# A change to a kernel

A Trainium2 kernel in raw Bass. Each change is traced through the code before it is run; then its result is given, and at the end why.

## The inputs

From the reference program:

~~~python
D_MODEL = 1024
BATCH = 1
SEQ = 256
DEPTH = 2
D_CONV = 256
CONV_WIDTH = 3
D_SSM = 256
SSM_GROUP = 16
N_SSM_GROUPS = D_SSM // SSM_GROUP
SSM_STATE = 64
DT_MIN = 1e-3
DT_MAX = 1e-1
N_Q_HEADS = 8
N_KV_HEADS = 2
HEAD_DIM = 64
D_ATTN = N_Q_HEADS * HEAD_DIM
D_KV = N_KV_HEADS * HEAD_DIM
WINDOW = 128
BLOCK = 128
N_BRANCH = 3
D_FF = 2816
ALPHA = (2 * DEPTH) ** 0.25
BETA = (8 * DEPTH) ** -0.25
LN_EPS = 1e-5
D_IN = 3 * D_CONV + D_SSM + D_ATTN + 2 * D_KV + N_BRANCH * D_MODEL
kernel_name = 'hybrid_gated_conv_s5_swa_macaron_deepnorm'
~~~

The reference program's inputs, by name, type and shape:

~~~text
x: float32 [1, 256, 1024]
ffn1_w_gate: float32 [2, 1024, 2816]
ffn1_w_up: float32 [2, 1024, 2816]
ffn1_w_down: float32 [2, 2816, 1024]
ln1_g: float32 [2, 1024]
ln1_b: float32 [2, 1024]
w_in: float32 [2, 1024, 4864]
conv_w: float32 [2, 3, 256]
conv_b: float32 [2, 256]
ssm_a_re: float32 [2, 16, 64]
ssm_a_im: float32 [2, 16, 64]
ssm_log_dt: float32 [2, 16]
ssm_b_re: float32 [2, 16, 64, 16]
ssm_b_im: float32 [2, 16, 64, 16]
ssm_c_re: float32 [2, 16, 16, 64]
ssm_c_im: float32 [2, 16, 16, 64]
ssm_d: float32 [2, 256]
ssm_w_glu: float32 [2, 256, 256]
attn_sinks: float32 [2, 8]
w_br_conv: float32 [2, 256, 1024]
w_br_ssm: float32 [2, 256, 1024]
w_br_attn: float32 [2, 512, 1024]
w_out: float32 [2, 1024, 1024]
ln2_g: float32 [2, 1024]
ln2_b: float32 [2, 1024]
ffn2_w_gate: float32 [2, 1024, 2816]
ffn2_w_up: float32 [2, 1024, 2816]
ffn2_w_down: float32 [2, 2816, 1024]
ln3_g: float32 [2, 1024]
ln3_b: float32 [2, 1024]
~~~

## The kernel

This version passes the check below. Parts that the changes do not touch are left out, as marked.

~~~python
import math
from contextlib import ExitStack
import concourse.bass as bass
from concourse import mybir
F32 = mybir.dt.float32
F32R = mybir.dt.float32r
BF16 = mybir.dt.bfloat16
ALU = mybir.AluOpType
ACT = mybir.ActivationFunctionType
AX = mybir.AxisListType
P = 128
DEPTH, D, SEQ, DFF = 2, 1024, 256, 2816
KC = D // P
NT = SEQ // P
ALPHA = (2 * DEPTH) ** 0.25
EPS = 1e-5
UPPER_FIRST = (4, 5, 6, 7, 0, 1, 2, 3)
SLOTS = 3
CHUNK = 2048
STEPS = DFF // 256
FFN_CHUNKS = 3 * STEPS
PROJ_CHUNKS = 19
MIX_CHUNKS = PROJ_CHUNKS + 8
LAYER_CHUNKS = 2 * FFN_CHUNKS + MIX_CHUNKS
# ... lines 25 to 27 left out
BRANCH = (19, 20, 21, 23)
OUT = (22, 24, 25, 26)
BRANCH_BANKS = ((0, 1, 2), (4, 5, 6), (7, 4, 5), (4, 5, 6))
OFF_B, OFF_C, OFF_H, OFF_U, OFF_Q, OFF_K, OFF_G = 0, 256, 512, 768, 1024, 1536, 1792
HD, HEADS = 64, 8
STATE_TILES = 8
MASKED = -3.0e38
TWO_PI_A = 6.28125
TWO_PI_B = 1.934051513671875e-3
TWO_PI = 2 * math.pi
TWO_PI_C = TWO_PI - TWO_PI_A - TWO_PI_B
ROUND = 1.5 * 2.0 ** 23
DMAS = [1] * LAYER_CHUNKS
# ... lines 41 to 44 left out
LANDED = [16 * sum(DMAS[_j] for _j in range(_k % SLOTS, _k + 1, SLOTS)) for _k in range(LAYER_CHUNKS)]
LANDED_LAYER = [16 * sum(DMAS[_s::SLOTS]) for _s in range(SLOTS)]
N_LN = 96
ROW_ARE, ROW_AIM, ROW_DT, ROW_CW, ROW_CB, ROW_D, N_SMALL = 0, 16, 32, 48, 60, 64, 68
POOL_LINKS, DVE_LINKS = 76, 59
class Events:
    def __init__(self, sem, layer, before=0, unit=1):
        self.sem, self.layer, self.before, self.unit = sem, layer, before, unit
    def at(self, l, n):
        return l * (self.layer * self.unit) + (n + self.before) * self.unit
class Chain:
    def __init__(self, layer):
        self.layer, self.n, self.base = layer, 0, 0
    def enter(self, l):
        self.before = self.n
        self.base = l * self.layer
    def leave(self):
        assert self.n - self.before == self.layer, (self.n - self.before, self.layer)
    def next(self):
        self.n += 1
        return self.base + self.n
def trunk(nc, x, ffn1_w_gate, ffn1_w_up, ffn1_w_down, ln1_g, ln1_b, w_in, conv_w, conv_b,
# ... lines 67 to 70 left out
    with ctx:
        def sb(name, shape, dt=F32):
            return ctx.enter_context(nc.sbuf_tensor(name, shape, dt))
        def overlay(first, second):
            size = [sum(4 * math.prod(shape[1:]) for _, shape, _ in s) for s in (first, second)]
            held, brief = (second, first) if size[1] >= size[0] else (first, second)
            with ExitStack() as own:
                over = [own.enter_context(nc.sbuf_tensor(*a)) for a in brief]
            kept = [sb(*a) for a in held]
            return over + kept if held is second else kept + over
# ... lines 81 to 84 left out
        ax = sb("ax", [P, NT, D])
        gates, res, xTf, gb = overlay(
            [("gates", [P, 3, KC, SEQ], F32)],
            [("res", [P, NT, D], F32), ("xTf", [P, KC, SEQ], F32), ("gb", [P, 2, D], F32)])
# ... lines 89 to 126 left out
        ln_cur = sb("ln_cur", [P, 6, KC])
# ... lines 128 to 133 left out
        zero_b = sb("zero_b", [P, 512], BF16)
        powers = sb("powers", [P, 2])
        mhalf, alpha = powers[:, 0:1], powers[:, 1:2]
        ps = ctx.enter_context(nc.psum_tensor("ps", [P, 8, 512], F32))
        acc = ps[:, 0:4, :].rearrange("p (t h) n -> p t h n", t=NT)
        def sem(name):
            return ctx.enter_context(nc.semaphore(name))
        x_landed, small_landed, out_stored = sem("x_landed"), sem("small_landed"), sem("out_stored")
        landed = [sem(f"landed{s}") for s in range(SLOTS)]
        layer_landed = Events(sem("layer_landed"), 7, unit=16)
        glu_landed = Events(sem("glu_landed"), 1, unit=16)
        zeros_made = Events(sem("zeros_made"), 1)
        gb_landed = Events(sem("gb_landed"), 6, unit=16)
        consts_made = sem("consts_made")
        rows_made, pro_tp, pro_small = (
            sem("rows_made"), sem("pro_tp"), sem("pro_small"))
# ... lines 150 to 153 left out
        h_made = Events(sem("h_made"), 2 * STEPS)
        h_hi = Events(sem("h_hi"), 2 * STEPS)
        h_lo = Events(sem("h_lo"), 2 * STEPS)
        res_made = Events(sem("res_made"), 3 * NT)
        var_made = Events(sem("var_made"), 3 * NT)
        rstd_made = Events(sem("rstd_made"), 3 * NT)
        xn_made = Events(sem("xn_made"), 3 * 3)
        tp_made = Events(sem("tp_made"), 3 * NT, before=NT)
        tp_upper = Events(sem("tp_upper"), 3, before=1)
        xTf_dve = Events(sem("xTf_dve"), 3, before=NT)
        xTf_act = Events(sem("xTf_act"), 3 * NT, before=NT)
        x_hi = Events(sem("x_hi"), 3 * 3, before=3)
        x_lo = Events(sem("x_lo"), 3 * 3, before=3)
        x_made = Events(sem("x_made"), 3 * NT)
        acc_done = Events(sem("acc_done"), 3 * 2)
        ax_made = Events(sem("ax_made"), 3 * NT, before=NT)
        in_made = Events(sem("in_made"), 1)
# ... lines 171 to 215 left out
        dve_chain, pool_chain = sem("dve_chain"), sem("pool_chain")
        def cols(slot):
            return slot[:, :].rearrange("p (c n) -> p c n", c=KC)
        def wide(slot):
            return slot[:, :].rearrange("p (c n) -> p c n", c=2)
        block = ctx.enter_context(nc.Block())
        @block.sync
        def _(sp):
            sp.dma_start(res[:, :, :], x[0].rearrange("(t p) d -> p t d", p=P)).then_inc(x_landed, 16)
            sp.sem_inc(lo_made.sem, SLOTS)
            sp.sem_inc(used.sem, SLOTS)
            def load(l, k, parts, slot=None):
                slot = k % SLOTS if slot is None else slot
                sp.wait_ge(lo_made.sem, lo_made.at(l, k - SLOTS + 1))
                sp.sem_inc(carried, 1)
                for dst, src in parts(raw[slot]):
                    sp.dma_start(dst, src).then_inc(landed[slot], 16)
            def at_layer(w, l):
                return w[bass.ds(l, 1)].rearrange("a r n -> (a r) n")
            def columns(w, l, c0):
                return lambda r: [(cols(r), at_layer(w, l).rearrange("(c p) n -> p c n", p=P)[:, :, bass.ds(c0, 256)])]
            def rows(w, l, r0):
                return lambda r: [(wide(r), at_layer(w, l)[bass.ds(r0, 256)].rearrange("(c p) n -> p c n", p=P))]
            def load_norm(l, g, b):
                for n, v in enumerate((g, b)):
                    sp.dma_start(gb[:, n, :], v[bass.ds(l, 1)].to_broadcast([P, D])).then_inc(gb_landed.sem, 16)
            def load_ffn(l, f, w_gate, w_up, w_down, after_two, after_step, before_last):
                k0 = FFN0[f]
                load(l, k0, columns(w_gate, l, 0))
                load(l, k0 + 1, columns(w_up, l, 0))
                after_two()
                load(l, k0 + 2, columns(w_gate, l, 256))
                load(l, k0 + 3, columns(w_up, l, 256))
                load(l, k0 + 4, rows(w_down, l, 0))
                after_step()
                with sp.Fori(2, STEPS) as i:
                    load(l, k0 + i * 3 - 1, columns(w_gate, l, i * 256), 2)
                    load(l, k0 + i * 3, columns(w_up, l, i * 256), 0)
                    load(l, k0 + i * 3 + 1, rows(w_down, l, i * 256 - 256), 1)
                before_last()
                load(l, k0 + FFN_CHUNKS - 1, rows(w_down, l, DFF - 256))
            def q_columns(l, a):
                def parts(r):
                    src = at_layer(w_in, l).rearrange("(c p) n -> p c n", p=P)
                    for m in range(2):
                        for hf in range(2):
                            c0, to = OFF_Q + (4 * hf + 2 * a + m) * HD, (2 * m + hf) * HD
                            yield cols(r)[:, :, to:to + HD], src[:, :, c0:c0 + HD]
                return parts
            def branch_columns(l, j):
                def parts(r):
                    n = slice(256 * j, 256 * j + 256)
                    yield cols(r)[:, 0:2, :], at_layer(w_br_conv, l).rearrange("(c p) n -> p c n", p=P)[:, :, n]
                    yield cols(r)[:, 2:4, :], at_layer(w_br_ssm, l).rearrange("(c p) n -> p c n", p=P)[:, :, n]
                    for hf in range(2):
                        src = at_layer(w_br_attn, l)[hf * 256:hf * 256 + 256]
                        yield cols(r)[hf * HD:hf * HD + HD, 4:8, :], src.rearrange("(m p) n -> p m n", p=HD)[:, :, n]
                return parts
            with sp.Fori(0, DEPTH) as l:
# ... lines 275 to 286 left out
                def nothing():
                    pass
# ... lines 289 to 302 left out
                def norm2():
                    sp.wait_ge(sum_made.sem, sum_made.at(l, 4))
                    load_norm(l, ln2_g, ln2_b)
                def norm3():
                    sp.wait_ge(ax_made.sem, ax_made.at(l, 2 * NT))
                    load_norm(l, ln3_g, ln3_b)
                load_ffn(l, 1, ffn2_w_gate, ffn2_w_up, ffn2_w_down, norm2, nothing, norm3)
            for t in range(NT):
                sp.wait_ge(x_made.sem, x_made.at(DEPTH - 1, 2 * NT + t + 1))
                sp.dma_start(out[0, t * P:t * P + P, :], res[:, t, :]).then_inc(out_stored, 16)
            sp.wait_ge(out_stored, 16 * NT)
        @block.tensor
        def _(pe):
            mm = nc.tensor.matmul
            def take(l, k):
                pe.wait_ge(lo_made.sem, lo_made.at(l, k + 1))
            def project(slot, bank, l=None, fresh=None):
                h, w = cols(w_hi[slot]), cols(w_lo[slot])
                for m in range(2):
                    o = ps[:, bank, m * SEQ:m * SEQ + SEQ]
                    for i, c in enumerate(UPPER_FIRST):
                        if fresh is not None and m == 0 and c in (4, 0):
                            pe.wait_ge(x_lo.sem, x_lo.at(l, 3 * fresh - (1 if c else 0)))
                        n = slice(m * P, m * P + P)
                        mm(o, h[:, c, n], xT[:, c, 0, :], start=i == 0, stop=False)
                        mm(o, h[:, c, n], xT[:, c, 1, :], start=False, stop=False)
                        last = mm(o, w[:, c, n], xT[:, c, 0, :], start=False, stop=i == KC - 1)
                last.then_inc(used.sem, 1)
            def accumulate(slot, buf, start=False, stop=False, tiles=range(NT), halves=((0, 1),)):
                h, w = wide(w_hi[slot]), wide(w_lo[slot])
                for t in tiles:
# ... lines 334 to 341 left out
                        if half == (0,):
                            last.then_inc(acc_done.sem, 1)
                return last
            def transposes(l, norm, t, src, fresh=True):
                b = 6 - 2 * t
                for c in UPPER_FIRST:
                    if fresh and c == 4:
                        pe.wait_ge(xn_made.sem, xn_made.at(l, norm * 3 + t + 1))
                    elif fresh and t and c == 0:
                        pe.wait_ge(xn_made.sem, xn_made.at(l, norm * 3 + 3))
                    last = nc.tensor.transpose(ps[:, b + c // 4, (c % 4) * P:(c % 4) * P + P],
                                               src[:, t, c * P:c * P + P], ident[:, :])
                    if t and c == KC - 1:
                        last.then_inc(tp_upper.sem, 1)
                last.then_inc(tp_made.sem, 1)
            def open_acc(l, n):
                pe.wait_ge(res_made.sem, res_made.at(l, n))
                for t in range(NT):
                    for h in range(2):
                        mm(acc[:, t, h, :], zero_b[:, 0:P], zero_b[:, :], start=True, stop=False,
                           skip_group_check=True)
            def ffn(l, f, norm):
                k0, s0 = FFN0[f], f * STEPS
                take(l, k0)
                project(0, 4, l, norm)
                take(l, k0 + 1)
                project(1, 5)
                def step(i):
                    take(l, k0 + i * 3 - 1)
                    pe.wait_ge(silu_made.sem, silu_made.at(l, s0 + i))
                    project(2, 4)
                    take(l, k0 + i * 3)
                    pe.wait_ge(h_made.sem, h_made.at(l, s0 + i))
                    project(0, 5)
                    take(l, k0 + i * 3 + 1)
                    pe.wait_ge(h_lo.sem, h_lo.at(l, s0 + i))
                with pe.Fori(1, STEPS - 1) as i:
                    step(i)
                    accumulate(1, 0).then_inc(used.sem, 1)
                step(STEPS - 1)
                accumulate(1, 0, tiles=(0,))
                take(l, k0 + FFN_CHUNKS - 1)
                pe.wait_ge(h_lo.sem, h_lo.at(l, s0 + STEPS))
                accumulate(2, 1, stop=True, tiles=(0,)).then_inc(acc_done.sem, 1)
                accumulate(1, 0, tiles=(1,)).then_inc(used.sem, 1)
                accumulate(2, 1, stop=True, tiles=(1,), halves=((0,), (1,))).then_inc(used.sem, 1)
            def norm_transposes(l, norm):
                for t in range(NT):
                    transposes(l, norm, t, res)
            pe.wait_ge(x_landed, 16)
            pe.wait_ge(consts_made, 1)
            for t in range(NT):
                transposes(0, 0, t, res, fresh=False)
            pe.wait_ge(rows_made, 1)
            pe.wait_ge(small_landed, 16 * 12)
            nc.tensor.transpose(ps[:, 0, 0:N_LN], ln_rows, ident[0:N_LN, 0:N_LN])
            nc.tensor.transpose(ps[:, 0, P:P + N_SMALL], small_rows, ident[0:N_SMALL, 0:N_SMALL]).then_inc(pro_tp, 1)
            pe.wait_ge(pro_small, 1)
            for t in range(NT):
                for h in range(2):
                    mm(acc[:, t, h, :], zero_b[:, 0:P], zero_b[:, :], start=True, stop=False, skip_group_check=True)
            with pe.Fori(0, DEPTH) as l:
                ffn(l, 0, 0)
                norm_transposes(l, 0)
                def chunk(k):
                    take(l, MIX0 + k)
                    if k >= 2:
                        pe.wait_ge(proj_read.sem, proj_read.at(l, k - 1))
                    if k != KV:
                        project((MIX0 + k) % SLOTS, 4 + k % 2)
# ... lines 412 to 425 left out
                def input_states(q):
                    if q >= 1:
                        pe.wait_ge(bu_made.sem, bu_made.at(l, q))
                    for t in range(2 * q, 2 * q + 2):
                        for ri in range(2):
                            last = mm(ps[:, t % 2, ri * SEQ:ri * SEQ + SEQ], bTz[:, t, ri, :], uT[:, t // 4, :],
                                      start=True, stop=True)
                    last.then_inc(bu_done.sem, 1)
# ... lines 434 to 550 left out
                def output(j, tiles=range(NT), halves=((0, 1),)):
                    k = MIX0 + OUT[j]
                    take(l, k)
                    pe.wait_ge(sum_lo.sem, sum_lo.at(l, j + 1))
                    return accumulate(k % SLOTS, j % 2, start=j == 0, stop=j == 3, tiles=tiles, halves=halves)
# ... lines 556 to 566 left out
                norm_transposes(l, 1)
                open_acc(l, 2 * NT)
                ffn(l, 1, 2)
                norm_transposes(l, 2)
                open_acc(l, 3 * NT)
        @block.scalar
        def _(sc_):
            act_ = nc.scalar.activation
            def split(l, k, slot=None, land=None):
                s = k % SLOTS if slot is None else slot
                n = LANDED[k] if land is None else land
                sc_.wait_ge(landed[s], l * LANDED_LAYER[s] + n)
                sc_.wait_ge(used.sem, used.at(l, k - SLOTS + 1))
                nc.scalar.copy(w_hi[s][:, :], raw[s][:, :]).then_inc(hi_made.sem, 1)
            def silu(l, n, k):
                sc_.wait_ge(used.sem, used.at(l, k + 1))
                act_(act[:, :, :], ps[:, 4, :].rearrange("p (m t) -> p m t", m=2), ACT.Silu).then_inc(silu_made.sem, 1)
            def hidden_hi(l, n, k, buf=0):
                sc_.wait_ge(h_made.sem, h_made.at(l, n))
                sc_.wait_ge(used.sem, used.at(l, k + 1))
                nc.scalar.copy(rows_hi[:, buf], hid[:, :, :]).then_inc(h_hi.sem, 1)
            def discretise(l):
                sc_.wait_ge(in_made.sem, in_made.at(l, 1))
                act_(sc[:, 0, :], in_cur[:, 2, :], ACT.Exp).then_inc(state_act.sem, 1)
                sc_.wait_ge(state_dve.sem, state_dve.at(l, 1))
                act_(st_cur[:, 0], sc[:, 1, :], ACT.Exp).then_inc(state_act.sem, 1)
                sc_.wait_ge(state_dve.sem, state_dve.at(l, 2))
                act_(st_cur[:, 2], sc[:, 2, :], ACT.Sin).then_inc(state_act.sem, 1)
                act_(sc[:, 3, :], sc[:, 2, :], ACT.Sin, scale=0.5).then_inc(state_act.sem, 1)
            def ffn(l, f, ahead):
                k0, s0 = FFN0[f], f * STEPS
                if not ahead:
                    split(l, k0)
                    split(l, k0 + 1)
                split(l, k0 + 2)
                silu(l, 1, k0)
                split(l, k0 + 3)
                def step(i, last):
                    hidden_hi(l, s0 + i, k0 + i * 3 - 2)
                    split(l, k0 + i * 3 + 1, 1, LANDED[k0 + 1] + i * 16)
                    silu(l, i + 1, k0 + i * 3 - 1)
                    split(l, k0 + i * 3 + 2, 2, LANDED[k0 + 2] + i * 16)
                    if not last:
                        split(l, k0 + i * 3 + 3, 0, LANDED[k0] + i * 16 + 16)
                step(1, False)
                if not f:
                    discretise(l)
                with sc_.Fori(2, STEPS - 1) as i:
                    step(i, False)
                step(STEPS - 1, True)
                hidden_hi(l, s0 + STEPS, k0 + FFN_CHUNKS - 3, 1)
            def x_split(ks, t):
                tok = slice(t * P, t * P + P)
                nc.scalar.copy(xT[:, ks, 0, tok], xTf[:, ks, tok]).then_inc(x_hi.sem, 1)
            def norm(l, n0, norm_):
                for t in range(NT):
                    n = norm_ * NT + t + 1
                    if t:
                        sc_.wait_ge(tp_upper.sem, tp_upper.at(l, norm_ + 1))
                    else:
                        sc_.wait_ge(tp_made.sem, tp_made.at(l, n))
                    for c in range(4 * t, KC):
                        last = act_(xTf[:, c, t * P:t * P + P], ps[:, 6 - 2 * t + c // 4, (c % 4) * P:(c % 4 + 1) * P],
                                    ACT.Identity, scale=ln_cur[:, 2 * norm_, c:c + 1],
                                    bias=ln_cur[:, 2 * norm_ + 1, c:c + 1])
                    last.then_inc(xTf_act.sem, 1)
                    sc_.wait_ge(xTf_act.sem, xTf_act.at(l, n))
                    x_split(slice(4 * t, KC), t)
                sc_.wait_ge(xTf_dve.sem, xTf_dve.at(l, norm_ + 1))
                x_split(slice(0, 4), 1)
            dma = nc.scalar.dma_start
            dma(dt_rows[:, :], ssm_log_dt.rearrange("l (t g) -> (l t) g", g=2)).then_inc(small_landed, 16)
            for row, v in ((ROW_ARE, ssm_a_re), (ROW_AIM, ssm_a_im)):
                dma(small_rows[row:row + 16, :],
                    v.rearrange("l (t g) s -> (l t) (g s)", g=2)).then_inc(small_landed, 16)
            dma(small_rows[ROW_CW:ROW_CW + 12, :],
                conv_w.rearrange("l w (c p) -> (l w c) p", p=P)).then_inc(small_landed, 16)
            for row, v in ((ROW_CB, conv_b), (ROW_D, ssm_d)):
                dma(small_rows[row:row + 4, :], v.rearrange("l (c p) -> (l c) p", p=P)).then_inc(small_landed, 16)
            for n, v in enumerate((ln1_g, ln1_b, ln2_g, ln2_b, ln3_g, ln3_b)):
                dma(ln_rows[16 * n:16 * n + 16, :], v.rearrange("l (c p) -> (l c) p", p=P)).then_inc(small_landed, 16)
            for t in range(NT):
                if t:
                    sc_.wait_ge(tp_upper.sem, tp_upper.at(0, 0))
                else:
                    sc_.wait_ge(tp_made.sem, tp_made.at(0, 1 - NT))
                nc.scalar.copy(xTf[:, 4:KC, t * P:t * P + P],
                               ps[:, 7 - 2 * t, :].rearrange("p (c n) -> p c n", c=4)).then_inc(xTf_act.sem, 1)
                if t == 0:
                    sc_.wait_ge(xTf_dve.sem, xTf_dve.at(0, 1 - NT))
                sc_.wait_ge(xTf_act.sem, xTf_act.at(0, t + 1 - NT))
                x_split(slice(4 * t, KC), t)
            sc_.wait_ge(xTf_dve.sem, xTf_dve.at(0, 0))
            x_split(slice(0, 4), 1)
            with sc_.Fori(0, DEPTH) as l:
                ffn(l, 0, False)
                split(l, MIX0)
                split(l, MIX0 + 1)
                norm(l, 0, 0)
                def bank(k):
                    return ps[:, 4 + k % 2, :]
                def read(k, dst):
                    sc_.wait_ge(used.sem, used.at(l, MIX0 + k + 1))
                    nc.scalar.copy(dst, bank(k).rearrange("p (m t) -> p m t", m=2)).then_inc(proj_read.sem, 1)
                def gate(k):
                    sc_.wait_ge(used.sem, used.at(l, MIX0 + k + 1))
                    g = k - GATE0
                    act_(gates[:, g // 4, 2 * (g % 4):2 * (g % 4) + 2, :], bank(k).rearrange("p (m t) -> p m t", m=2),
                         ACT.Sigmoid).then_inc(proj_read.sem, 1)
                def states(q):
                    sc_.wait_ge(bu_done.sem, bu_done.at(l, q + 1))
                    if q:
                        sc_.wait_ge(xre_made.sem, xre_made.at(l, q))
                        sc_.wait_ge(xim_made.sem, xim_made.at(l, q))
                    nc.scalar.copy(bu[:, :, :, :], ps[:, 0:2, :].rearrange("p b (r t) -> p b r t", r=2)
                                   ).then_inc(bu_made.sem, 1)
                def probs_out(g0, n):
                    for g in range(g0, g0 + n):
                        sc_.wait_ge(pT_done.sem, pT_done.at(l, g + 1))
                        i = 4 * (g - g0)
                        nc.scalar.copy(probsT[:, i:i + 4, :], ps[:, 6 + g % 2, :].rearrange("p (c n) -> p c n", c=4)
                                       ).then_inc(pT_made.sem, 1)
                def attn_hi(n, blk):
                    sc_.wait_ge(pv_done.sem, pv_done.at(l, n))
                    nc.scalar.copy(y_attn[:, :, 0, blk * P:blk * P + P], ps[:, 3, :].rearrange("p (m q) -> p m q", m=4)
                                   ).then_inc(ya_hi.sem, 1)
# ... lines 693 to 775 left out
                def sum_hi_(j):
                    sc_.wait_ge(sum_made.sem, sum_made.at(l, j + 1))
                    if j >= 2:
                        sc_.wait_ge(used.sem, used.at(l, MIX0 + OUT[j - 2] + 1))
                    nc.scalar.copy(rows_hi[:, j % 2], hid[:, :, :]).then_inc(sum_hi.sem, 1)
                split(l, MIX0 + 22)
                sum_hi_(0)
# ... lines 783 to 790 left out
                split(l, FFN0[1] + 1)
                norm(l, 0, 1)
                ffn(l, 1, True)
                norm(l, 0, 2)
        @block.gpsimd
        def _(pool):
            links = Chain(POOL_LINKS)
            tt, memset = nc.gpsimd.tensor_tensor, nc.gpsimd.memset
            for tile in (ident[:, :], mask[:, :], zero_b[:, :], kz[:, :, :], vz[:, :, :, :],
                         cTz[:, :, :, :], cv_z[:, :, :]):
                memset(tile, 0.0).then_inc(pool_chain, 1)
                pool.wait_ge(pool_chain, links.next())
            memset(mhalf[:, :], -0.5).then_inc(pool_chain, 1)
            pool.wait_ge(pool_chain, links.next())
            nc.gpsimd.affine_select(out=ident[:, :], in_=ident[:, :], compare_op=ALU.not_equal, fill=1.0,
                                    base=0, pattern=[[-1, P]], channel_multiplier=1).then_inc(pool_chain, 1)
            pool.wait_ge(pool_chain, links.next())
            nc.gpsimd.affine_select(out=mask[:, :], in_=mask[:, :], compare_op=ALU.is_ge, fill=MASKED,
                                    base=-1, pattern=[[1, 2 * P]], channel_multiplier=-1).then_inc(pool_chain, 1)
            pool.wait_ge(pool_chain, links.next())
            nc.gpsimd.affine_select(out=mask[:, :], in_=mask[:, :], compare_op=ALU.is_ge, fill=MASKED,
                                    base=P, pattern=[[-1, 2 * P]], channel_multiplier=1).then_inc(pool_chain, 1)
            pool.wait_ge(pool_chain, links.next())
            pool.sem_inc(consts_made, 1)
            pool.wait_ge(x_landed, 16)
            memset(alpha[:, :], ALPHA).then_inc(pool_chain, 1)
            pool.wait_ge(pool_chain, links.next())
            for t in range(NT):
                nc.gpsimd.tensor_scalar(ax[:, t, :], res[:, t, :], ALPHA, None, ALU.mult).then_inc(ax_made.sem, 1)
            def norm(l, norm_):
                for t in range(NT):
                    pool.wait_ge(var_made.sem, var_made.at(l, norm_ * NT + t + 1))
                    tt(rstd[:, t:t + 1], veps[:, t:t + 1], mhalf[:, :], ALU.pow).then_inc(rstd_made.sem, 1)
                pool.wait_ge(gb_landed.sem, gb_landed.at(l, 2 * norm_ + 2))
                for t in range(NT):
                    pool.wait_ge(tp_made.sem, tp_made.at(l, norm_ * NT + t + 1))
                    tt(res[:, t, :], res[:, t, :], gb[:, 0, :], ALU.mult).then_inc(pool_chain, 1)
                    pool.wait_ge(pool_chain, links.next())
                    tt(res[:, t, :], res[:, t, :], gb[:, 1, :], ALU.add).then_inc(x_made.sem, 1)
                for t in range(NT):
                    pool.wait_ge(x_made.sem, x_made.at(l, norm_ * NT + t + 1))
                    tt(ax[:, t, :], res[:, t, :], alpha[:, :].to_broadcast([P, D]), ALU.mult).then_inc(ax_made.sem, 1)
            with pool.Fori(0, DEPTH) as l:
                links.enter(l)
                pool.wait_ge(cur_made.sem, cur_made.at(l, 1))
                n = 1
                while n < SEQ:
                    k = min(STATE_TILES, 512 // n)
                    for t in range(0, STATE_TILES, k):
# ... lines 840 to 854 left out
                        pool.wait_ge(pool_chain, links.next())
                        tt(rot_s[:, tl, n:2 * n], t0, t1, ALU.add).then_inc(pool_chain, 1)
                        pool.wait_ge(pool_chain, links.next())
                    n *= 2
                pool.sem_inc(rot_made.sem, 1)
                norm(l, 0)
                def turn_in(q):
                    tl = slice(2 * q, 2 * q + 2)
                    pool.wait_ge(bu_made.sem, bu_made.at(l, q + 1))
                    tt(tp[:, 0], bu[:, :, 1, :], rot_c[:, tl, :], ALU.mult).then_inc(pool_chain, 1)
                    pool.wait_ge(pool_chain, links.next())
                    tt(tp[:, 1], bu[:, :, 0, :], rot_s[:, tl, :], ALU.mult).then_inc(pool_chain, 1)
                    pool.wait_ge(pool_chain, links.next())
                    if q:
                        pool.wait_ge(c_done.sem, c_done.at(l, q))
                    tt(sw[:, 1], tp[:, 0], tp[:, 1], ALU.subtract).then_inc(wim_made.sem, 1)
                def turn_out(q):
                    tl = slice(2 * q, 2 * q + 2)
                    pool.wait_ge(z_made.sem, z_made.at(l, q + 1))
                    tt(tp[:, 0], bu[:, :, 0, :], rot_s[:, tl, :], ALU.mult).then_inc(pool_chain, 1)
                    pool.wait_ge(pool_chain, links.next())
                    tt(tp[:, 1], bu[:, :, 1, :], rot_c[:, tl, :], ALU.mult).then_inc(pool_chain, 1)
                    pool.wait_ge(pool_chain, links.next())
                    tt(sw[:, 1], tp[:, 0], tp[:, 1], ALU.add).then_inc(xim_made.sem, 1)
                def normalise(S, blk, n):
                    tt(S[:, :, :], S[:, :, :], rden[:, blk, :].rearrange("p (h o) -> p h o", o=1)
                       .to_broadcast([P, HEADS, n]), ALU.mult).then_inc(probs_made.sem, 1)
# ... lines 882 to 890 left out
                for q in (2, 3):
                    turn_in(q)
                    turn_out(q)
                norm(l, 1)
                norm(l, 2)
                links.leave()
        @block.vector
        def _(dve):
            links = Chain(DVE_LINKS)
            tt, ts, stt = nc.vector.tensor_tensor, nc.vector.tensor_scalar, nc.vector.scalar_tensor_tensor
            copy = nc.vector.tensor_copy
            def f32(t):
                return t.bitcast(F32)
            def rest(l, k, slot=None):
                s = k % SLOTS if slot is None else slot
                dve.wait_ge(hi_made.sem, hi_made.at(l, k + 1))
                tt(w_lo[s][:, :], raw[s][:, :], f32(w_hi[s][:, :]), ALU.subtract).then_inc(lo_made.sem, 1)
            def hidden(l, n, k, waits=True):
                dve.wait_ge(used.sem, used.at(l, k + 1))
                if waits:
                    dve.wait_ge(h_lo.sem, h_lo.at(l, n - 1))
                dve.wait_ge(silu_made.sem, silu_made.at(l, n))
                tt(hid[:, :, :], act[:, :, :], ps[:, 5, :].rearrange("p (m t) -> p m t", m=2), ALU.mult
                   ).then_inc(h_made.sem, 1)
            def hidden_lo(l, n, buf=0):
                dve.wait_ge(h_hi.sem, h_hi.at(l, n))
                tt(rows_lo[:, buf], hid[:, :, :], f32(rows_hi[:, buf]), ALU.subtract).then_inc(h_lo.sem, 1)
            def ffn(l, f, ahead, early=None, late=None):
                k0, s0 = FFN0[f], f * STEPS
                if not ahead:
                    rest(l, k0)
                    rest(l, k0 + 1)
                rest(l, k0 + 2)
                rest(l, k0 + 3)
                hidden(l, s0 + 1, k0 + 1, False)
                def step(i, last):
                    hidden_lo(l, s0 + i)
                    rest(l, k0 + i * 3 + 1, 1)
                    rest(l, k0 + i * 3 + 2, 2)
                    hidden(l, s0 + 1 + i, k0 + i * 3)
                    if not last:
                        rest(l, k0 + i * 3 + 3, 0)
                step(1, False)
                if early:
                    early()
                with dve.Fori(2, STEPS - 1) as i:
                    step(i, False)
                if late:
                    late()
                step(STEPS - 1, True)
                hidden_lo(l, s0 + STEPS, 1)
            def x_rest(l, n, ks, t):
                dve.wait_ge(x_hi.sem, x_hi.at(l, n))
                tok = slice(t * P, t * P + P)
                tt(xT[:, ks, 1, tok], xTf[:, ks, tok], f32(xT[:, ks, 0, tok]), ALU.subtract).then_inc(x_lo.sem, 1)
            def norm(l, norm_, k, scale):
                def residual(t, ns):
                    dve.wait_ge(ax_made.sem, ax_made.at(l, norm_ * NT + t + 1 - NT))
                    at = slice(512 * ns.start, 512 * ns.stop)
                    return stt(res[:, t, at], ps[:, 2 * t + ns.start:2 * t + ns.stop, :].rearrange("p b n -> p (b n)"),
                               scale, ax[:, t, at], ALU.mult, ALU.add)
                def stats(t, h):
                    return nc.vector.bn_stats(bnst[:, t, h, :], res[:, t, h * 512:h * 512 + 512])
                def deviation(t):
                    dve.wait_ge(dve_chain, links.next())
                    dve.sem_inc(carried, 1)
                    nc.vector.bn_aggr(mv[:, t, :], bnst[:, t, :, :]).then_inc(dve_chain, 1)
                    dve.wait_ge(dve_chain, links.next())
                    ts(veps[:, t:t + 1], mv[:, t, 1:2], EPS, None, ALU.add).then_inc(var_made.sem, 1)
                    dve.wait_ge(rstd_made.sem, rstd_made.at(l, norm_ * NT + t + 1))
                def normalise(t, at):
                    ts(res[:, t, at], res[:, t, at], mv[:, t, 0:1], rstd[:, t:t + 1], ALU.subtract, ALU.mult
                       ).then_inc(xn_made.sem, 1)
                dve.wait_ge(acc_done.sem, acc_done.at(l, 2 * norm_ + 1))
                residual(0, slice(0, 2)).then_inc(res_made.sem, 1)
                dve.wait_ge(res_made.sem, res_made.at(l, norm_ * NT + 1))
                stats(0, 0)
                stats(0, 1).then_inc(dve_chain, 1)
                deviation(0)
                normalise(0, slice(0, D))
                dve.wait_ge(acc_done.sem, acc_done.at(l, 2 * norm_ + 2))
                residual(1, slice(0, 1)).then_inc(dve_chain, 1)
                dve.wait_ge(dve_chain, links.next())
                stats(1, 0)
                dve.wait_ge(used.sem, used.at(l, k + 1))
                residual(1, slice(1, 2)).then_inc(res_made.sem, 1)
                dve.wait_ge(res_made.sem, res_made.at(l, norm_ * NT + 2))
                stats(1, 1).then_inc(dve_chain, 1)
                deviation(1)
                normalise(1, slice(D // 2, D))
                normalise(1, slice(0, D // 2))
                x_rest(l, norm_ * 3 + 1, slice(0, KC), 0)
                dve.wait_ge(tp_made.sem, tp_made.at(l, norm_ * NT + 2))
                for c in range(4):
                    last = ts(xTf[:, c, P:2 * P], ps[:, 4, c * P:c * P + P],
                              ln_cur[:, 2 * norm_, c:c + 1], ln_cur[:, 2 * norm_ + 1, c:c + 1], ALU.mult, ALU.add)
                last.then_inc(xTf_dve.sem, 1)
                x_rest(l, norm_ * 3 + 2, slice(4, KC), 1)
                x_rest(l, norm_ * 3 + 3, slice(0, 4), 1)
            for t in range(NT):
                dve.wait_ge(tp_made.sem, tp_made.at(0, t + 1 - NT))
                copy(xTf[:, 0:4, t * P:t * P + P], ps[:, 6 - 2 * t, :].rearrange("p (c n) -> p c n", c=4)
                     ).then_inc(xTf_dve.sem, 1)
                x_rest(0, t - 2, slice(4 * t, KC), t)
            x_rest(0, 0, slice(0, 4), 1)
            dve.wait_ge(small_landed, 16 * 12)
            for g in range(2):
                last = copy(small_rows[ROW_DT:ROW_DT + 16, g * HD:g * HD + HD], dt_rows[:, g:g + 1].to_broadcast([16, HD]))
            last.then_inc(rows_made, 1)
            dve.wait_ge(pro_tp, 1)
            copy(lnT[:, :, :, :].rearrange("p n l c -> p (n l c)"), ps[:, 0, 0:N_LN])
            copy(smallT[:, :], ps[:, 0, P:P + N_SMALL]).then_inc(pro_small, 1)
            dve.wait_ge(pro_small, 1)
            with dve.Fori(0, DEPTH) as l:
                links.enter(l)
                rest(l, 0)
                rest(l, 1)
                copy(ln_cur[:, :, :], lnT[:, :, bass.ds(l, 1), :].rearrange("p n a c -> p n (a c)"))
                copy(cw_cur[:, :, :].rearrange("p w c -> p (w c)"), smallT[:, bass.ds(l * 6 + ROW_CW, 6)])
                copy(cb_cur[:, :], smallT[:, bass.ds(l * 2 + ROW_CB, 2)])
# ... lines 1011 to 1017 left out
                    def after(instruction):
                        instruction.then_inc(dve_chain, 1)
                        return links.next()
# ... lines 1021 to 1068 left out
                ffn(l, 0, True, discretise, input_matrices)
                rest(l, MIX0)
                norm(l, 0, MIX0 - 1, 0.5)
                rest(l, MIX0 + 1)
                def turn_in(q):
                    tl = slice(2 * q, 2 * q + 2)
                    if not q:
                        dve.wait_ge(rot_made.sem, rot_made.at(l, 1))
                    dve.wait_ge(bu_made.sem, bu_made.at(l, q + 1))
                    tt(td[:, 0], bu[:, :, 0, :], rot_c[:, tl, :], ALU.mult)
                    tt(td[:, 1], bu[:, :, 1, :], rot_s[:, tl, :], ALU.mult).then_inc(dve_chain, 1)
                    dve.wait_ge(dve_chain, links.next())
                    if q:
                        dve.wait_ge(c_done.sem, c_done.at(l, q))
                    tt(sw[:, 0], td[:, 0], td[:, 1], ALU.add).then_inc(dve_chain, 1)
                    dve.wait_ge(dve_chain, links.next())
                def scan(q):
# ... lines 1086 to 1092 left out
                def turn_out(q):
                    tl = slice(2 * q, 2 * q + 2)
                    dve.wait_ge(z_made.sem, z_made.at(l, q + 1))
                    tt(td[:, 0], bu[:, :, 0, :], rot_c[:, tl, :], ALU.mult)
                    tt(td[:, 1], bu[:, :, 1, :], rot_s[:, tl, :], ALU.mult).then_inc(dve_chain, 1)
                    dve.wait_ge(dve_chain, links.next())
                    tt(sw[:, 0], td[:, 0], td[:, 1], ALU.subtract).then_inc(xre_made.sem, 1)
                def scaled_scores(S, n, bank, keys):
                    dve.wait_ge(scores_done.sem, scores_done.at(l, n))
                    k = keys.stop - keys.start
                    band = mask[:, keys].rearrange("p (o k) -> p o k", o=1).to_broadcast([P, HEADS, k])
                    src = ps[:, bank:bank + HEADS * k // 512, :].rearrange("p b (h k) -> p (b h) k", k=k)
                    stt(S[:, :, :], src, HD ** -0.5, band, ALU.mult, ALU.add).then_inc(s_made.sem, 1)
                def attn_rest(n, blk):
                    dve.wait_ge(ya_hi.sem, ya_hi.at(l, n))
                    tok = slice(blk * P, blk * P + P)
                    tt(y_attn[:, :, 1, tok], ps[:, 3, :].rearrange("p (m q) -> p m q", m=4),
                       f32(y_attn[:, :, 0, tok]), ALU.subtract).then_inc(ya_lo.sem, 1)
# ... lines 1111 to 1124 left out
                def sum_rest(j):
                    dve.wait_ge(sum_hi.sem, sum_hi.at(l, j + 1))
                    tt(rows_lo[:, j % 2], hid[:, :, :], f32(rows_hi[:, j % 2]), ALU.subtract).then_inc(sum_lo.sem, 1)
                def lo(k):
                    rest(l, MIX0 + k)
# ... lines 1130 to 1211 left out
                sum_rest(3)
                rest(l, FFN0[1])
                norm(l, 1, FFN0[1] - 1, 1.0)
                rest(l, FFN0[1] + 1)
                ffn(l, 1, True)
                norm(l, 2, LAYER_CHUNKS - 1, 0.5)
                links.leave()
_INPUTS = ["x", "ffn1_w_gate", "ffn1_w_up", "ffn1_w_down", "ln1_g", "ln1_b", "w_in", "conv_w", "conv_b",
           "ssm_a_re", "ssm_a_im", "ssm_log_dt", "ssm_b_re", "ssm_b_im", "ssm_c_re", "ssm_c_im", "ssm_d",
           "ssm_w_glu", "attn_sinks", "w_br_conv", "w_br_ssm", "w_br_attn", "w_out", "ln2_g", "ln2_b",
           "ffn2_w_gate", "ffn2_w_up", "ffn2_w_down", "ln3_g", "ln3_b"]
def kernel(**inputs):
# ... lines 1224 to 1228 left out
    for name in _INPUTS:
        a = np.ascontiguousarray(inputs[name])
        arrays[f"in_{name}"] = a
        args.append(nc.dram_tensor(f"in_{name}", a.shape, mybir.dt.from_np(a.dtype), kind="ExternalInput").ap())
    args.append(nc.dram_tensor("out", (1, SEQ, D), F32, kind="ExternalOutput").ap())
# ... lines 1234 to 1236 left out
~~~

## The check

Each version is built for the chip and then run in the instruction-level simulator with its race detector on. The run must end, and the outputs must be finite and agree with the reference within bounds. A version can fail by a data race, a semaphore race, a deadlock, NaN or inf, wrong values, a read of memory that it has not written, or a refusal by the build. The simulator fills memory that was never written with NaN and refuses most reads of bytes that still belong to an earlier tile.

## Change 1, to the kernel above

~~~diff
--- before.py
+++ after.py
@@ -60,6 +60,7 @@
         self.base = l * self.layer
     def leave(self):
         assert self.n - self.before == self.layer, (self.n - self.before, self.layer)
+        self.base = self.layer * (DEPTH - 1)
     def next(self):
         self.n += 1
         return self.base + self.n
@@ -143,7 +144,7 @@
         layer_landed = Events(sem("layer_landed"), 7, unit=16)
         glu_landed = Events(sem("glu_landed"), 1, unit=16)
         zeros_made = Events(sem("zeros_made"), 1)
-        gb_landed = Events(sem("gb_landed"), 6, unit=16)
+        gb_landed = Events(sem("gb_landed"), 6, before=1, unit=16)
         consts_made = sem("consts_made")
         rows_made, pro_tp, pro_small = (
             sem("rows_made"), sem("pro_tp"), sem("pro_small"))
@@ -154,17 +155,18 @@
         h_made = Events(sem("h_made"), 2 * STEPS)
         h_hi = Events(sem("h_hi"), 2 * STEPS)
         h_lo = Events(sem("h_lo"), 2 * STEPS)
-        res_made = Events(sem("res_made"), 3 * NT)
+        res_made = Events(sem("res_made"), 3 * NT, before=NT)
         var_made = Events(sem("var_made"), 3 * NT)
         rstd_made = Events(sem("rstd_made"), 3 * NT)
-        xn_made = Events(sem("xn_made"), 3 * 3)
+        xn_made = Events(sem("xn_made"), 3 * 3, before=3)
         tp_made = Events(sem("tp_made"), 3 * NT, before=NT)
         tp_upper = Events(sem("tp_upper"), 3, before=1)
-        xTf_dve = Events(sem("xTf_dve"), 3, before=NT)
+        xTf_dve = Events(sem("xTf_dve"), 3, before=1)
         xTf_act = Events(sem("xTf_act"), 3 * NT, before=NT)
         x_hi = Events(sem("x_hi"), 3 * 3, before=3)
         x_lo = Events(sem("x_lo"), 3 * 3, before=3)
-        x_made = Events(sem("x_made"), 3 * NT)
+        x_made = Events(sem("x_made"), 3 * NT, before=NT)
+        out_made = [sem(f"out_made{t}") for t in range(NT)]
         acc_done = Events(sem("acc_done"), 3 * 2)
         ax_made = Events(sem("ax_made"), 3 * NT, before=NT)
         in_made = Events(sem("in_made"), 1)
@@ -224,6 +226,7 @@
             sp.dma_start(res[:, :, :], x[0].rearrange("(t p) d -> p t d", p=P)).then_inc(x_landed, 16)
             sp.sem_inc(lo_made.sem, SLOTS)
             sp.sem_inc(used.sem, SLOTS)
+            sp.wait_ge(small_landed, 16 * 12)
             def load(l, k, parts, slot=None):
                 slot = k % SLOTS if slot is None else slot
                 sp.wait_ge(lo_made.sem, lo_made.at(l, k - SLOTS + 1))
@@ -308,7 +311,7 @@
                     load_norm(l, ln3_g, ln3_b)
                 load_ffn(l, 1, ffn2_w_gate, ffn2_w_up, ffn2_w_down, norm2, nothing, norm3)
             for t in range(NT):
-                sp.wait_ge(x_made.sem, x_made.at(DEPTH - 1, 2 * NT + t + 1))
+                sp.wait_ge(out_made[t], 1)
                 sp.dma_start(out[0, t * P:t * P + P, :], res[:, t, :]).then_inc(out_stored, 16)
             sp.wait_ge(out_stored, 16 * NT)
         @block.tensor
@@ -342,12 +345,12 @@
                         if half == (0,):
                             last.then_inc(acc_done.sem, 1)
                 return last
-            def transposes(l, norm, t, src, fresh=True):
+            def transposes(l, norm, t, src):
                 b = 6 - 2 * t
                 for c in UPPER_FIRST:
-                    if fresh and c == 4:
+                    if c == 4:
                         pe.wait_ge(xn_made.sem, xn_made.at(l, norm * 3 + t + 1))
-                    elif fresh and t and c == 0:
+                    elif t and c == 0:
                         pe.wait_ge(xn_made.sem, xn_made.at(l, norm * 3 + 3))
                     last = nc.tensor.transpose(ps[:, b + c // 4, (c % 4) * P:(c % 4) * P + P],
                                                src[:, t, c * P:c * P + P], ident[:, :])
@@ -388,19 +391,15 @@
             def norm_transposes(l, norm):
                 for t in range(NT):
                     transposes(l, norm, t, res)
-            pe.wait_ge(x_landed, 16)
             pe.wait_ge(consts_made, 1)
-            for t in range(NT):
-                transposes(0, 0, t, res, fresh=False)
+            pe.wait_ge(small_landed, 16 * 12)
             pe.wait_ge(rows_made, 1)
-            pe.wait_ge(small_landed, 16 * 12)
             nc.tensor.transpose(ps[:, 0, 0:N_LN], ln_rows, ident[0:N_LN, 0:N_LN])
             nc.tensor.transpose(ps[:, 0, P:P + N_SMALL], small_rows, ident[0:N_SMALL, 0:N_SMALL]).then_inc(pro_tp, 1)
-            pe.wait_ge(pro_small, 1)
-            for t in range(NT):
-                for h in range(2):
-                    mm(acc[:, t, h, :], zero_b[:, 0:P], zero_b[:, :], start=True, stop=False, skip_group_check=True)
             with pe.Fori(0, DEPTH) as l:
+                norm_transposes(l, -1)
+                pe.wait_ge(pro_small, 1)
+                open_acc(l, 0)
                 ffn(l, 0, 0)
                 norm_transposes(l, 0)
                 def chunk(k):
@@ -567,8 +566,6 @@
                 norm_transposes(l, 1)
                 open_acc(l, 2 * NT)
                 ffn(l, 1, 2)
-                norm_transposes(l, 2)
-                open_acc(l, 3 * NT)
         @block.scalar
         def _(sc_):
             act_ = nc.scalar.activation
@@ -627,8 +624,8 @@
                         sc_.wait_ge(tp_made.sem, tp_made.at(l, n))
                     for c in range(4 * t, KC):
                         last = act_(xTf[:, c, t * P:t * P + P], ps[:, 6 - 2 * t + c // 4, (c % 4) * P:(c % 4 + 1) * P],
-                                    ACT.Identity, scale=ln_cur[:, 2 * norm_, c:c + 1],
-                                    bias=ln_cur[:, 2 * norm_ + 1, c:c + 1])
+                                    ACT.Identity, scale=ln_cur[:, 2 * (norm_ % 3), c:c + 1],
+                                    bias=ln_cur[:, 2 * (norm_ % 3) + 1, c:c + 1])
                     last.then_inc(xTf_act.sem, 1)
                     sc_.wait_ge(xTf_act.sem, xTf_act.at(l, n))
                     x_split(slice(4 * t, KC), t)
@@ -645,21 +642,12 @@
                 dma(small_rows[row:row + 4, :], v.rearrange("l (c p) -> (l c) p", p=P)).then_inc(small_landed, 16)
             for n, v in enumerate((ln1_g, ln1_b, ln2_g, ln2_b, ln3_g, ln3_b)):
                 dma(ln_rows[16 * n:16 * n + 16, :], v.rearrange("l (c p) -> (l c) p", p=P)).then_inc(small_landed, 16)
-            for t in range(NT):
-                if t:
-                    sc_.wait_ge(tp_upper.sem, tp_upper.at(0, 0))
-                else:
-                    sc_.wait_ge(tp_made.sem, tp_made.at(0, 1 - NT))
-                nc.scalar.copy(xTf[:, 4:KC, t * P:t * P + P],
-                               ps[:, 7 - 2 * t, :].rearrange("p (c n) -> p c n", c=4)).then_inc(xTf_act.sem, 1)
-                if t == 0:
-                    sc_.wait_ge(xTf_dve.sem, xTf_dve.at(0, 1 - NT))
-                sc_.wait_ge(xTf_act.sem, xTf_act.at(0, t + 1 - NT))
-                x_split(slice(4 * t, KC), t)
-            sc_.wait_ge(xTf_dve.sem, xTf_dve.at(0, 0))
-            x_split(slice(0, 4), 1)
+            sc_.wait_ge(consts_made, 1)
             with sc_.Fori(0, DEPTH) as l:
-                ffn(l, 0, False)
+                split(l, 0)
+                split(l, 1)
+                norm(l, 0, -1)
+                ffn(l, 0, True)
                 split(l, MIX0)
                 split(l, MIX0 + 1)
                 norm(l, 0, 0)
@@ -791,7 +779,6 @@
                 split(l, FFN0[1] + 1)
                 norm(l, 0, 1)
                 ffn(l, 1, True)
-                norm(l, 0, 2)
         @block.gpsimd
         def _(pool):
             links = Chain(POOL_LINKS)
@@ -811,16 +798,22 @@
             nc.gpsimd.affine_select(out=mask[:, :], in_=mask[:, :], compare_op=ALU.is_ge, fill=MASKED,
                                     base=P, pattern=[[-1, 2 * P]], channel_multiplier=1).then_inc(pool_chain, 1)
             pool.wait_ge(pool_chain, links.next())
+            for tile, value in ((ln_cur[:, 4, :], 1.0), (ln_cur[:, 5, :], 0.0), (alpha[:, :], ALPHA)):
+                memset(tile, value).then_inc(pool_chain, 1)
+                pool.wait_ge(pool_chain, links.next())
             pool.sem_inc(consts_made, 1)
             pool.wait_ge(x_landed, 16)
-            memset(alpha[:, :], ALPHA).then_inc(pool_chain, 1)
-            pool.wait_ge(pool_chain, links.next())
-            for t in range(NT):
-                nc.gpsimd.tensor_scalar(ax[:, t, :], res[:, t, :], ALPHA, None, ALU.mult).then_inc(ax_made.sem, 1)
-            def norm(l, norm_):
+            pool.sem_inc(xn_made.sem, 3)
+            pool.sem_inc(res_made.sem, NT)
+            for n, value in ((0, 1.0), (1, 0.0)):
+                memset(gb[:, n, :], value).then_inc(pool_chain, 1)
+                pool.wait_ge(pool_chain, links.next())
+            pool.sem_inc(gb_landed.sem, 16)
+            def deviations(l, norm_):
                 for t in range(NT):
                     pool.wait_ge(var_made.sem, var_made.at(l, norm_ * NT + t + 1))
                     tt(rstd[:, t:t + 1], veps[:, t:t + 1], mhalf[:, :], ALU.pow).then_inc(rstd_made.sem, 1)
+            def apply(l, norm_):
                 pool.wait_ge(gb_landed.sem, gb_landed.at(l, 2 * norm_ + 2))
                 for t in range(NT):
                     pool.wait_ge(tp_made.sem, tp_made.at(l, norm_ * NT + t + 1))
@@ -832,6 +825,7 @@
                     tt(ax[:, t, :], res[:, t, :], alpha[:, :].to_broadcast([P, D]), ALU.mult).then_inc(ax_made.sem, 1)
             with pool.Fori(0, DEPTH) as l:
                 links.enter(l)
+                apply(l, -1)
                 pool.wait_ge(cur_made.sem, cur_made.at(l, 1))
                 n = 1
                 while n < SEQ:
@@ -857,7 +851,8 @@
                         pool.wait_ge(pool_chain, links.next())
                     n *= 2
                 pool.sem_inc(rot_made.sem, 1)
-                norm(l, 0)
+                deviations(l, 0)
+                apply(l, 0)
                 def turn_in(q):
                     tl = slice(2 * q, 2 * q + 2)
                     pool.wait_ge(bu_made.sem, bu_made.at(l, q + 1))
@@ -891,9 +886,15 @@
                 for q in (2, 3):
                     turn_in(q)
                     turn_out(q)
-                norm(l, 1)
-                norm(l, 2)
+                deviations(l, 1)
+                apply(l, 1)
+                deviations(l, 2)
                 links.leave()
+            pool.wait_ge(gb_landed.sem, gb_landed.at(DEPTH, 0))
+            pool.wait_ge(xn_made.sem, xn_made.at(DEPTH, -2))
+            tt(res[:, 0, :], res[:, 0, :], gb[:, 0, :], ALU.mult).then_inc(pool_chain, 1)
+            pool.wait_ge(pool_chain, links.next())
+            tt(res[:, 0, :], res[:, 0, :], gb[:, 1, :], ALU.add).then_inc(out_made[0], 1)
         @block.vector
         def _(dve):
             links = Chain(DVE_LINKS)
@@ -979,20 +980,16 @@
                 deviation(1)
                 normalise(1, slice(D // 2, D))
                 normalise(1, slice(0, D // 2))
+            def turned(l, norm_):
                 x_rest(l, norm_ * 3 + 1, slice(0, KC), 0)
                 dve.wait_ge(tp_made.sem, tp_made.at(l, norm_ * NT + 2))
                 for c in range(4):
                     last = ts(xTf[:, c, P:2 * P], ps[:, 4, c * P:c * P + P],
-                              ln_cur[:, 2 * norm_, c:c + 1], ln_cur[:, 2 * norm_ + 1, c:c + 1], ALU.mult, ALU.add)
+                              ln_cur[:, 2 * (norm_ % 3), c:c + 1], ln_cur[:, 2 * (norm_ % 3) + 1, c:c + 1],
+                              ALU.mult, ALU.add)
                 last.then_inc(xTf_dve.sem, 1)
                 x_rest(l, norm_ * 3 + 2, slice(4, KC), 1)
                 x_rest(l, norm_ * 3 + 3, slice(0, 4), 1)
-            for t in range(NT):
-                dve.wait_ge(tp_made.sem, tp_made.at(0, t + 1 - NT))
-                copy(xTf[:, 0:4, t * P:t * P + P], ps[:, 6 - 2 * t, :].rearrange("p (c n) -> p c n", c=4)
-                     ).then_inc(xTf_dve.sem, 1)
-                x_rest(0, t - 2, slice(4 * t, KC), t)
-            x_rest(0, 0, slice(0, 4), 1)
             dve.wait_ge(small_landed, 16 * 12)
             for g in range(2):
                 last = copy(small_rows[ROW_DT:ROW_DT + 16, g * HD:g * HD + HD], dt_rows[:, g:g + 1].to_broadcast([16, HD]))
@@ -1004,6 +1001,7 @@
             with dve.Fori(0, DEPTH) as l:
                 links.enter(l)
                 rest(l, 0)
+                turned(l, -1)
                 rest(l, 1)
                 copy(ln_cur[:, :, :], lnT[:, :, bass.ds(l, 1), :].rearrange("p n a c -> p n (a c)"))
                 copy(cw_cur[:, :, :].rearrange("p w c -> p (w c)"), smallT[:, bass.ds(l * 6 + ROW_CW, 6)])
@@ -1069,6 +1067,7 @@
                 ffn(l, 0, True, discretise, input_matrices)
                 rest(l, MIX0)
                 norm(l, 0, MIX0 - 1, 0.5)
+                turned(l, 0)
                 rest(l, MIX0 + 1)
                 def turn_in(q):
                     tl = slice(2 * q, 2 * q + 2)
@@ -1212,10 +1211,16 @@
                 sum_rest(3)
                 rest(l, FFN0[1])
                 norm(l, 1, FFN0[1] - 1, 1.0)
+                turned(l, 1)
                 rest(l, FFN0[1] + 1)
                 ffn(l, 1, True)
                 norm(l, 2, LAYER_CHUNKS - 1, 0.5)
                 links.leave()
+            dve.wait_ge(gb_landed.sem, gb_landed.at(DEPTH, 0))
+            dve.wait_ge(xn_made.sem, xn_made.at(DEPTH, 0))
+            tt(res[:, 1, :], res[:, 1, :], gb[:, 0, :], ALU.mult).then_inc(dve_chain, 1)
+            dve.wait_ge(dve_chain, links.next())
+            tt(res[:, 1, :], res[:, 1, :], gb[:, 1, :], ALU.add).then_inc(out_made[1], 1)
 _INPUTS = ["x", "ffn1_w_gate", "ffn1_w_up", "ffn1_w_down", "ln1_g", "ln1_b", "w_in", "conv_w", "conv_b",
            "ssm_a_re", "ssm_a_im", "ssm_log_dt", "ssm_b_re", "ssm_b_im", "ssm_c_re", "ssm_c_im", "ssm_d",
            "ssm_w_glu", "attn_sinks", "w_br_conv", "w_br_ssm", "w_br_attn", "w_out", "ln2_g", "ln2_b",
~~~

### Trace

1. The diff, in its order.
- `leave` sets `base = layer*(DEPTH-1)`.
- `gb_landed`, `res_made`, `xn_made` and `x_made` gain `before` = 1, NT, 3 and NT; `xTf_dve` goes from NT to 1. Two `out_made` semaphores are new.
- SP waits `small_landed` before the chunk loads and stores on `out_made[t]`.
- PE: prologue transposes of `res` (banks 4 to 7) and the opening of banks 0 to 3 move to the loop head; norm 2's move to the next trip. The `x_landed` wait goes.
- ACT: prologue copies go, `split(0)`, `split(1)` and `norm(-1)` head the loop, and `ln_cur` is indexed by `norm_ % 3`.
- Pool: memsets of `ln_cur` rows 4 and 5, `alpha` and `gb`; seeds on three semaphores; `norm` becomes `deviations` and `apply`; tile 0 is finished after the loop.
- DVE: `turned` is split off `norm`, `turned(l,-1)` sits after `rest(l,0)`, and tile 1 is finished after the loop.

2. Chain counts. Pool's loop had three norms with two links each; it now has `apply(-1)`, `apply(0)`, `apply(1)`, again 6, so the 76 of `leave` holds. With p prologue links, the first link after the loop should wait for p+152+1. `base`=76 plus n=p+76+1 gives that. DVE: `turned` holds no link, so 59 stands; the tail waits for 59+59+1=119, the next increment after 118. Both agree.

3. Seeds and `xn_made`. Pool waits `x_landed` 16, then adds 3. PE `transposes(0,-1,t)` waits `xn_made.at(0,-3+t+1)`: 1 for t=0, 2 for t=1 upper, 3 for t=1 lower. Does the lost `x_landed` wait on PE expose `res`? No: `pool.wait_ge(x_landed, 16)` precedes the seed in sequencer order. In trip 1 the values are 9-2+3=10, 11, 12. Layer 0's norm 2 raises the count from 9 to 10 (tile 0), 11 (tile 1 upper), 12 (lower), matching `normalise(1, slice(D // 2, D))` first. DVE's first own increment lies behind `acc_done`, hence behind PE's three waits, so the two sources cannot be confused.

4. `tp_made`, `tp_upper`, `xTf_act`, `xTf_dve`, `x_hi`, `x_lo`. Norm -1 in layer 0: `tp_made.at(0,-1)`=1 and `at(0,0)`=2; `tp_upper.at(0,0)`=1; `xTf_act.at(0,-1)`=1, then 2; `xTf_dve.at(0,0)`=1, against one increment by `turned`; `x_hi.at(0,-2)`=1 to 3. Norm 0 gives `xTf_dve` 2 and norm 1 gives 3; layer 1's first is 4. PE's `project` waits `x_lo.at(0,-1)`=2 and `at(0,0)`=3. All sums match with one set per norm.

5. PSUM. Transposes fill banks 6,7 (t=0) and 4,5 (t=1). Could `project(0, 4)` overwrite bank 4 while DVE reads it? `turned` reads bank 4 in the four `ts`, then its second `x_rest` needs `x_hi`, and ACT gives that only after its bank 5 reads; PE waits `x_lo` 2 first. DVE's own completion of the `ts` precedes the later `x_rest` increment on the same FIFO engine, and ACT also waits `xTf_dve` before the third. Closed.

6. Banks 0 to 3. In trip 0 the small transposes fill bank 0, DVE copies them and raises `pro_small`; `open_acc(l,0)` comes after `pe.wait_ge(pro_small, 1)` and `res_made.at(0,0)`=2, the Pool seed. In trip 1 it waits 6+2=8, reached after norm 2's second full residual. Norm 0 on DVE then waits 3 and 4, matching the seed plus its own increments. The bank is free each time.

7. `ln_cur`. `-1 % 3` is 2, so rows 4 and 5 are read. Layer 0 gets 1.0 and 0.0 from Pool, each memset waited through the chain before `consts_made`. ACT waits `consts_made`; DVE reaches it through `pro_tp`, which PE raises after waiting. Layer 1 reads layer 0's ln3 rows. Can DVE's `copy(ln_cur...)` overrun ACT's reads? It stands after `turned`, whose last `x_rest` waits `x_hi.at(l,0)`; ACT raises that after waiting `xTf_act` for all its activations. Closed.

8. `gb`. Pool writes ones and zeros, waits each, then adds 16. `apply(0,-1)` waits `at(0,0)`=16, norm 0 waits 48, norm 1 waits 80, layer 1's -1 waits 96+16=112, and the tail 192+16=208: prologue 16 plus twelve DMAs of 16. Could the ln1 load overwrite `gb`, or its increments meet the 16, before `apply(l,-1)` has read? The wait before that load is in left-out lines (params_and_norm1). The printed sibling waits `ax_made.at(l, 2 * NT)`; a wait of that family at `(l,0)` is l*6+2, which `apply(l,-1)` supplies. This cannot be checked further here. For norm 3, the count 6 is the end of `apply(l,1)`.

9. `res`, `ax`. `apply` waits `tp_made` per tile before changing `res`, and `x_made.at(l,-1)`=1, then 2, before `ax`. DVE's residual in norm 0 waits `ax_made.at(l,-1)` and `at(l,0)`, so Pool's reads of `res` are over before the overwrite. Layer 0 yields x·1+0 and ax = ALPHA·x, the old values. `alpha` is written before `consts_made`.

10. Deadlock. DVE `rest(1,0)` needs ACT `split(1,0)`, which needs a landed chunk and `used.at(1,-2)`, all from layer 0's matmuls. DVE blocks there only after `normalise`, so PE can transpose. ACT does both splits before `norm`; neither needs DVE's turned part. Pool's `deviations(l,2)` precede the next `apply`, so `rstd_made` is never behind `tp_made`. In trip 0 SP waits `small_landed`, which ACT's queue issues without conditions; PE's `rows_made` comes from DVE, which waits only `small_landed`. `ffn(l,0,True)` on ACT then starts with `split(l,2)`, waiting `used.at(l,0)`, all of the preceding layer. No cycle.

11. Tails. Pool waits `xn_made.at(2,-2)`=18-2+3=19, the increment of layer 1's tile 0; DVE waits 21, covering both halves of tile 1. Each multiplies, waits its chain, adds and raises its `out_made`. Operands are SBUF fp32 on all partitions, start at partition 0 and touch no PSUM. The old tail's `tp_made` wait is not needed, since nothing transposes the final `res`. SP stores each tile after its own semaphore. `ax` of the last layer has no reader.

12. Weighing. Every printed count agrees on the first, second and closing trips. The riskiest new access is `apply(l,-1)` reading `gb` at the head of a layer, against the ln1 load. Its data side is closed by `gb_landed.at(l, 2 * norm_ + 2)`; the load's gate is unseen. Next comes the `ln_cur` overwrite, closed by `dve.wait_ge(x_hi.sem, x_hi.at(l, n))`. The forecast is that the version passes.

Verdict before the run: it passes the check (chance of passing: 85 in 100).

### Result

The version passed the check.

## Why change 1 passed

A near version deadlocked:

~~~text
DeadlockException: Deadlock detected!
simulate(): machine quiescent with 43 timeline(s) still parked — deadlock:
  core 0 I-3153: parked on SemWait { wait: SyncWait { sync_type: semaphore, id: 127, ant_name: Some("xTf_dve"), wait_mode: sem_ge_reg, wait_value: None, wait_reg: Some("Activation_tmp_3150") }, receive_overhead_ns: 8 }
  core 0 I-3913: parked on SemWait { wait: SyncWait { sync_type: semaphore, id: 140, ant_name: Some("cur_made"), wait_mode: sem_ge_reg, wait_value: None, wait_reg: Some("Pool_tmp_3910") }, receive_overhead_ns: 35 }
[cut]
~~~

From that version to this one:

~~~diff
--- before.py
+++ after.py
@@ -162,5 +162,5 @@
         tp_made = Events(sem("tp_made"), 3 * NT, before=NT)
         tp_upper = Events(sem("tp_upper"), 3, before=1)
-        xTf_dve = Events(sem("xTf_dve"), 3, before=NT)
+        xTf_dve = Events(sem("xTf_dve"), 3, before=1)
         xTf_act = Events(sem("xTf_act"), 3 * NT, before=NT)
         x_hi = Events(sem("x_hi"), 3 * 3, before=3)
~~~

The easiest place to break is the count on `xTf_dve`. The old prologue incremented it once per tile, twice in all, and `before=NT` counted those. Now `turned(l, -1)` increments it once, by `last.then_inc(xTf_dve.sem, 1)`. In `norm(l, 0, -1)` ACT waits `xTf_dve.at(l, norm_ + 1)`, which is `at(0, 0)`. With `before=1` that is 1, and the increment meets it. Norms 0 and 1 wait 2 and 3, and layer 1 starts at 3+0+1=4, again one per `turned`.

The near version differs only in `before=NT`, so the same wait asks for 2. DVE's next increment lies behind its third `x_rest`, which needs `x_hi` 3, and ACT raises that only in the `x_split(slice(0, 4), 1)` after the wait. That is a closed cycle. The message shows an ACT wait parked on `xTf_dve`. It also shows Pool parked on `cur_made`, likely because DVE, stuck in `turned`, never reaches the copies into `ln_cur` and its neighbours; the increment itself is left out.

The deciding rule comes from the code: `before` must equal the number of increments up to and including the one numbered zero. The message confirms the hang.

On a chip. No chip run of this version is shown, and a pass in the simulator leaves that open.

The trace in hindsight. Step 4 decided it: `xTf_dve.at(0,0)`=1 "against one increment by `turned`", then 2, 3 and 4. With `before=NT` the first value would be 2, the parked wait.

One statement in step 11 is false: "`ax` of the last layer has no reader". `apply(1, 1)` writes that `ax`, and norm 2's `residual` reads it; only the `ax` that the old code made after the final norm went unread. The verdict does not rest on it.

Step 8 guessed the gate of the ln1 load from a sibling wait, since those lines are left out. The pass shows that the checker found no fault there but does not show which wait guards it. Step 10's cycle check holds for this version.

To carry over. When a prologue step is folded into a loop, recount how many increments of each semaphore are now numbered zero or below, and set each offset from that count, since one engine may go from one increment per tile to one per norm.
